# A change to a kernel

A Trainium2 kernel in Tile for eight cores. Each change is traced through the code before it is run; then its result is given, and at the end why.

## The inputs

From the reference program:

~~~python
D_MODEL = 1024
BATCH = 1
SEQ = 512
DEPTH = 2
N_A_LAYERS = DEPTH // 2
N_B_LAYERS = DEPTH - N_A_LAYERS
DN_ALPHA = (2.0 * DEPTH) ** 0.25
DN_BETA = (8.0 * DEPTH) ** -0.25
LN_EPS = 1e-5
FFN_DIM = int(math.ceil(8 * D_MODEL / 3 / 256)) * 256
SGU_HIDDEN = 4 * D_MODEL
SGU_HALF = SGU_HIDDEN // 2
SGU_GROUPS = 8
SGU_GROUP_DIM = SGU_HALF // SGU_GROUPS
SGU_CHUNK = 128
N_HEADS = 16
N_KV_GROUPS = 4
HEADS_PER_GROUP = N_HEADS // N_KV_GROUPS
HEAD_DIM = D_MODEL // N_HEADS
CMP_LEN = 32
CMP_STRIDE = 16
PHI_HIDDEN = 256
SEL_LEN = 64
SEL_TOP_N = 8
N_LOCAL_BLOCKS = 2
WINDOW = 512
NSA_Q_BLOCK = 32
N_KV_SLOTS = 6
REL_BUCKETS = 32
REL_MAX_DIST = 128
NEG = -1e30
kernel_name = 'yoco_gmlp_nsa_macaron_deepnorm'
_drawn_inputs = setup_float32
def setup_float32(seed: int = 0) -> dict:
    key = jax.random.key(0)
    ks = jax.random.split(key, 24)
    f32 = jnp.float32
    def nrm(k, shape, scale):
        return jax.random.normal(k, shape, f32) * scale
    kv_scale = jnp.array([1.0, DN_BETA, 1.0, DN_BETA, 1.0, DN_BETA], f32)[None, :, None]
    kv_w = (nrm(ks[13], (D_MODEL, N_KV_SLOTS, N_KV_GROUPS * HEAD_DIM), D_MODEL ** -0.5) * kv_scale)
    return {
        'x': nrm(ks[0], (BATCH, SEQ, D_MODEL), 1.0),
        'rel_table': nrm(ks[1], (REL_BUCKETS, N_HEADS), 0.5),
        'ln_g': 1.0 + nrm(ks[2], (DEPTH, 3, D_MODEL), 0.05),
        'ln_b': nrm(ks[3], (DEPTH, 3, D_MODEL), 0.02),
        'ffn_w1': nrm(ks[4], (DEPTH, 2, D_MODEL, FFN_DIM), D_MODEL ** -0.5),
        'ffn_w3': nrm(ks[5], (DEPTH, 2, D_MODEL, FFN_DIM), D_MODEL ** -0.5),
        'ffn_w2': nrm(ks[6], (DEPTH, 2, FFN_DIM, D_MODEL), DN_BETA * FFN_DIM ** -0.5),
        'sgu_w_in': nrm(ks[7], (N_A_LAYERS, D_MODEL, SGU_HIDDEN), D_MODEL ** -0.5),
        'sgu_ln_g': 1.0 + nrm(ks[8], (N_A_LAYERS, SGU_HALF), 0.05),
        'sgu_ln_b': nrm(ks[9], (N_A_LAYERS, SGU_HALF), 0.02),
        'sgu_w_s': nrm(ks[10], (N_A_LAYERS, SGU_GROUPS, SGU_CHUNK, SGU_CHUNK), 0.05),
        'sgu_b_s': 1.0 + nrm(ks[11], (N_A_LAYERS, SGU_GROUPS, SGU_CHUNK), 0.05),
        'sgu_w_out': nrm(ks[12], (N_A_LAYERS, SGU_HALF, D_MODEL), DN_BETA * SGU_HALF ** -0.5),
        'kv_w': kv_w.reshape(D_MODEL, N_KV_SLOTS * N_KV_GROUPS * HEAD_DIM),
        'cmp_pe': nrm(ks[14], (2, CMP_LEN, HEAD_DIM), 0.5),
        'cmp_w1': nrm(ks[15], (2, CMP_LEN * HEAD_DIM, PHI_HIDDEN), (CMP_LEN * HEAD_DIM) ** -0.5),
        'cmp_b1': nrm(ks[16], (2, PHI_HIDDEN), 0.02),
        'cmp_w2': nrm(ks[17], (2, PHI_HIDDEN, HEAD_DIM), PHI_HIDDEN ** -0.5),
        'nsa_w_qg': nrm(ks[18], (N_B_LAYERS, D_MODEL, N_HEADS * HEAD_DIM + 3 * N_HEADS), D_MODEL ** -0.5),
        'nsa_w_o': nrm(ks[19], (N_B_LAYERS, N_HEADS * HEAD_DIM, D_MODEL), DN_BETA * (N_HEADS * HEAD_DIM) ** -0.5),
    }
def setup_float32(seed=0):
    import zlib
    import numpy as np
    out = dict(_drawn_inputs(seed))
    spreads = {}
    factors = {'rel_table': 4.711,
     'sgu_ln_g': 21.43,
     'sgu_ln_b': 51.509,
     'sgu_b_s': 5.0,
     'cmp_b1': 24.036}
    for name, (base, spread) in spreads.items():
        noise = np.random.default_rng([zlib.crc32(name.encode()), seed]).standard_normal(out[name].shape)
        drawn = base * np.exp(spread * noise) if base else spread * noise
        out[name] = jnp.asarray(drawn.astype(out[name].dtype))
    for name, factor in factors.items():
        out[name] = (out[name] * factor).astype(out[name].dtype)
    return out
def setup_inputs():
    return {k: jnp.asarray(v).astype(jnp.bfloat16) for k, v in setup_float32(0).items()}
~~~

## The kernel

This version passes the check below. Parts that the changes do not touch are left out, as marked.

~~~python
import math
from contextlib import ExitStack
import ml_dtypes
import numpy as np
import concourse.bass as bass
from concourse import mybir
BF = mybir.dt.bfloat16
F32 = mybir.dt.float32
I32 = mybir.dt.int32
ACT = mybir.ActivationFunctionType
OP = mybir.AluOpType
AX = mybir.AxisListType
GROUPS = [list(range(8))]
ALPHA = 4.0 ** 0.25
EPS = 1e-5
NEG = -1e30
C8 = ("core_a", "core_b", "hbm")
NT = 3
KT = [(0, 128), (128, 128), (256, 96)]
def input_shard_spec():
    return {
        "ffn_w1": (None, None, None, C8),
        "ffn_w3": (None, None, None, C8),
        "ffn_w2": (None, None, C8, None),
        "sgu_ln_g": (None, C8),
        "sgu_ln_b": (None, C8),
        "sgu_w_s": (None, C8, None, None),
        "sgu_b_s": (None, C8, None),
        "sgu_w_out": (None, C8, None),
        "nsa_w_o": (None, C8, None),
    }
def _buckets():
    n = np.arange(512)
    nf = np.maximum(n, 1).astype(np.float32)
    large = 16 + (np.log(nf / np.float32(16)) / np.float32(math.log(8.0)) * np.float32(16)).astype(np.int32)
    return np.where(n < 16, n, np.minimum(large, 31))
def _onehot():
    oh = np.zeros((33, 1024), np.float32)
    bk = _buckets()
    for e in range(1024):
        d = 511 - e
        oh[bk[d] if d >= 0 else 32, e] = 1.0
    return oh.astype(ml_dtypes.bfloat16)
LAT = {"PE": 0.15, "ACT": 0.15, "DVE": 0.13, "POOL": 0.15, "SP": 0.0, "NET": 0.2}
PE_NS = 1.0 / 1.95e3
WARM_T0 = 0.6
EV_DVE = 400
PE_SUM = {(0, 0), (0, 3), (2, 0), (3, 3), (4, 0), (5, 2), (5, 3)}
POOL_LN = {(0, 2), (0, 3), (1, 0), (2, 2), (3, 0), (3, 2), (3, 3), (4, 0), (4, 2), (5, 0), (5, 1), (5, 2), (5, 3)}
T1 = 4
T2 = 0
T3 = 2
ORD = 0
ORDERS = (
    "f0 k0 x0 f1 k1 x1 p0 f2 k2 x2 t1 f3 k3 x3 c0 t2 a0 a1 a2 a3",
    "f0 k0 x0 f1 k1 x1 p0 t1 k2 k3 c0 t2 f2 x2 f3 x3 a0 a1 a2 a3",
    "f0 k0 x0 f1 k1 x1 f2 k2 x2 p0 t1 k3 c0 t2 f3 x3 a0 a1 a2 a3",
)
TAILS = ("t0 l0 l1 l2 l3", "l0 t0 l1 l2 l3", "l0 l1 t0 l2 l3", "l0 l1 l2 t0 l3", "l0 l1 l2 l3")
PSB = 1
WARM_COLS = 5000
HOLD = 47.0
EV_SPLIT = 1
X1 = 3
RATE = 0.22
PRI = {
    "a1p": -237, "a3": 40, "a3p": -86, "bias": 126, "c0": -46, "f00": -19, "f00p": 22, "f01": 25, "f01p": -61, "f02": 24,
    "f02p": -254, "f03": 102, "f03p": 89, "f10": 30, "f10p": 10, "f11p": 170, "f12": 558, "f13p": 164, "f20": -65, "f20p": -28,
    "f21": -32, "f21p": -21, "f22p": -221, "f23": 2, "f23p": 115, "f30": 217, "f30p": -216, "f31": 966, "f31p": -96, "f32": -89,
    "f32p": -58, "f33": -95, "f33p": 17, "k0": 133, "k1": 64, "k2": -72, "k3": 249, "p0": 71, "pre": 56, "si0": 95,
    "si1": -119, "si2": -146, "si3": 210, "so0": 206, "so1": -682, "so1p": -267, "so2": -32, "so2p": 62, "so3": -39, "so3p": -242,
    "t0": 89, "t1": -26, "t3": 51, "tab": 6, "x00": -103, "x02n": -279, "x03": -88, "x03n": 89, "x10": -461, "x10n": 29,
    "x11": -81, "x11n": 135, "x12": 47, "x13": 100, "x13n": 25, "x20": 17, "x20n": 113, "x21": 140, "x21n": -129, "x22": 59,
    "x22n": 89, "x23n": -28, "x30n": -39, "x31": 2, "x31n": 224, "x32": -718, "x32n": 223, "x33": -320, "x33n": 196, "x40": 196,
    "x41": 116, "x41n": -81, "x42": 127, "x42n": 126, "x43": -532, "x43n": -130, "x50": 348, "x50n": -511, "x51": -118, "x51n": -33,
    "x52": 97, "x52n": -179, "x53": 260, "x53n": 107,
}
class Buf:
    def __init__(self, pool, shape, dt, tag, bufs, space):
        self.pool, self.shape, self.dt, self.tag, self.bufs, self.space = pool, shape, dt, tag, bufs, space
        self.tile = None
        self.slot = 0
        self.nops = 0
        self.acc = {}
        self.live = False
    def t(self):
        if self.tile is None:
            if self.tag is None:
                self.tile = self.pool.tile(self.shape, self.dt, name=f"b{id(self) % 9973}_{len(Buf.made)}")
            else:
                tg = f"{self.tag}_{self.slot}"
                self.tile = self.pool.tile(self.shape, self.dt, name=tg, tag=tg, bufs=1)
            Buf.made.append(self)
        return self.tile
    def __getitem__(self, idx):
        return self.t()[idx]
    made = []
class Op:
    __slots__ = ("eng", "dur", "fn", "deps", "succ", "prio", "bufs", "ndep", "ready", "start", "fin", "ins", "kind", "gate", "on", "key", "lab", "cols")
class Sched:
    def __init__(self):
        self.ops = []
        self.lab = ""
        Buf.made = []
    def op(self, eng, dur, fn, r=(), w=(), kind=None):
        o = Op()
        o.eng, o.dur, o.fn, o.kind = eng, dur, fn, kind
        o.prio = len(self.ops)
        o.lab = self.lab
        o.key = o.prio + PRI.get(self.lab, 0)
        o.deps, o.succ, o.bufs, o.ins, o.gate, o.on = set(), [], [], None, None, None
        for acc, wr in [(a, False) for a in r] + [(a, True) for a in w]:
            b, k = acc if isinstance(acc, tuple) else (acc, None)
            if b not in o.bufs:
                o.bufs.append(b)
            pe = eng == "PE"
            for kk, (lw, rd) in list(b.acc.items()):
                if k is None or kk is None or kk == k:
                    if lw is not None:
                        o.deps.add(lw)
                    if wr:
                        o.deps.update(rd)
                elif b.space == "PS":
                    if lw is not None and (lw.eng == "PE") != pe:
                        o.deps.add(lw)
                    if wr:
                        o.deps.update(d for d in rd if (d.eng == "PE") != pe)
        for acc, wr in [(a, False) for a in r] + [(a, True) for a in w]:
            b, k = acc if isinstance(acc, tuple) else (acc, None)
            if wr:
                if k is None:
                    b.acc = {None: (o, set())}
                else:
                    b.acc[k] = (o, set())
            else:
                lw, rd = b.acc.get(k, (None, set()))
                rd.add(o)
                b.acc[k] = (lw, rd)
        o.deps.discard(o)
        for b in o.bufs:
            b.nops += 1
        for d in o.deps:
            d.succ.append(o)
        self.ops.append(o)
        return o
    def run(self, fast_until=9.0):
        INF = 1e18
        engs = ["PE", "ACT", "DVE", "POOL", "SP"]
        free = dict.fromkeys(engs, 0.0)
        free["ACT"] = 0.1
        free["POOL"] = 1.1
        pend = {e: [] for e in engs}
        slots = {}
        dma_free = 0.0
        load_next = 0.0
        hs = 2.0
        remaining = {}
        for o in self.ops:
            o.ndep = len(o.deps)
            o.ready = 0.0
            for b in o.bufs:
                remaining[b] = b.nops
        order = []
        def push(o):
            for e in (["ACT", "DVE"] if o.eng == "EV" else [o.eng]):
                pend[e].append(o)
        for o in self.ops:
            if o.ndep == 0:
                push(o)
        bank = {}
        def avail(o, e):
            t = o.ready
            if e != "PE":
                for b in o.bufs:
                    if b.space == "PS":
                        for e2, f in bank.get(b, {}).items():
                            if e2 != e:
                                t = max(t, f + LAT[e2])
            for b in o.bufs:
                if b.tag is None or b.live:
                    continue
                fr = slots.setdefault((id(b.pool), b.tag), [(0.0, k) for k in range(b.bufs)])
                if not fr:
                    return INF
                t = max(t, min(fr)[0])
            return t
        n = len(self.ops)
        done = 0
        while done < n:
            best = None
            for e in engs:
                if not pend[e]:
                    continue
                if e == "SP":
                    o = min(pend[e], key=lambda o: o.prio)
                    a = avail(o, e)
                    c = (max(a, free[e], load_next, dma_free - 2.2, o.gate or 0.0), o.key, e, o)
                else:
                    av = [(avail(o, e), o) for o in pend[e]]
                    m = min(a for a, _ in av)
                    if m >= INF:
                        continue
                    t = max(free[e], m)
                    o = min((o for a, o in av if a <= t + 1e-9), key=lambda o: o.key + (EV_DVE if o.eng == "EV" and e == "DVE" else 0))
                    if o.eng == "EV":
                        oth = "DVE" if e == "ACT" else "ACT"
                        if max(free[oth], avail(o, oth)) < t - 1e-9:
                            continue
                    c = (t, o.key, e, o)
                if c[0] >= INF:
                    continue
                if best is None or c[:2] < best[:2]:
                    best = c
            if best is None:
                raise RuntimeError("scheduler stuck: " + str({e: len(p) for e, p in pend.items()}))
            t, _, e, o = best
            for p in pend.values():
                if o in p:
                    p.remove(o)
            o.start, o.on = t, e
            dur = o.dur[e] if isinstance(o.dur, dict) else o.dur
            for b in o.bufs:
                if b.tag is not None and not b.live:
                    fr = slots[(id(b.pool), b.tag)]
                    b.slot = min(fr)[1]
                    fr.remove(min(fr))
                    b.live = True
            if o.kind == "load" and e != "SP":
                d0 = max(dma_free, t + 1.05)
                dma_free = d0 + dur
                o.fin = dma_free + 0.9
                free[e] = t + 0.65
            elif o.kind == "load":
                d0 = max(dma_free, t + 1.05)
                dma_free = d0 + dur
                o.fin = dma_free + 0.9
                free[e] = t + 0.62
                load_next = t + (0.0 if t < fast_until else dur * 0.36 / RATE)
            elif o.kind == "net":
                trig = max(t, hs)
                d0 = max(dma_free, trig + 0.42)
                dma_free = d0 + dur
                o.fin = dma_free + 0.3
                free[e] = trig + 0.16
                hs = max(free[e] + 0.4, dma_free) + 0.27
            else:
                o.fin = t + dur
                free[e] = o.fin
                if e == "POOL":
                    hs = max(hs, o.fin + 0.67)
            lat = LAT[e]
            for b in o.bufs:
                if b.space == "PS" and e != "PE":
                    bank.setdefault(b, {})[e] = o.fin
            for b in o.bufs:
                remaining[b] -= 1
                if remaining[b] == 0 and b.tag is not None:
                    slots[(id(b.pool), b.tag)].append((o.fin + lat, b.slot))
            for s in o.succ:
                s.ndep -= 1
                s.ready = max(s.ready, o.fin + (0.0 if (s.eng == e and e == "PE") else lat))
                if s.ndep == 0:
                    push(s)
            order.append(o)
            done += 1
        order.sort(key=lambda o: (o.start, o.prio))
        return order
def kernel(tc, ins, outs):
    nc = tc.nc
    pid = nc.partition_id()
    with ExitStack() as es:
        W = es.enter_context(tc.sbuf_pool(name="weights", bufs=1))
        SB = es.enter_context(tc.sbuf_pool(name="work", bufs=2))
        PS = es.enter_context(tc.psum_pool(name="ps", bufs=2))
        K = Kern(tc, nc, ins, outs[0], pid, W, SB, PS)
        K.build()
        K.emit()
class Kern:
    def __init__(self, tc, nc, ins, out, pid, W, SB, PS):
        self.tc, self.nc, self.ins, self.out, self.pid = tc, nc, ins, out, pid
        self.W, self.SB, self.PS = W, SB, PS
        self.s = Sched()
        self.hold = 0.0
        self.V, self.S, self.T, self.G = nc.vector, nc.scalar, nc.tensor, nc.gpsimd
    def wb(self, shape, dt=BF, tag=None, bufs=1):
        return Buf(self.W, shape, dt, tag, bufs, "SB")
    def sb(self, tag, shape, dt=BF, bufs=2):
        return Buf(self.SB, shape, dt, tag, bufs, "SB")
    def ps(self, tag, shape=(128, 512), dt=F32):
        tag, n = ("ot", 2 - PSB) if tag == "ot" else ("m", 5 + PSB)
        return Buf(self.PS, list(shape), dt, tag, n, "PS")
    def load(self, buf, dst, src, nbytes, run=1024, key=None, eng="SP"):
        def fn(e):
            return (self.nc.sync if eng == "SP" else self.nc.scalar).dma_start(out=dst(), in_=src)
        eff = 1.0 if run >= 512 else 512.0 / run
        o = self.s.op(eng, nbytes * eff / 0.36e6, fn, w=[(buf, key)], kind="load")
        o.gate = self.hold
        return o
    def mm(self, steps, n, r, w, cols=None):
        def fn(e):
            i = None
            for (o, l, rh, st, sp) in steps:
                i = self.T.matmul(o(), l(), rh(), start=st, stop=sp)
            return i
        o = self.s.op("PE", len(steps) * max(n * PE_NS + 0.001, 0.026 if cols is None else 0.061), fn, r=r, w=w)
        o.cols = len(steps) * (n if cols is None else cols)
        return o
    def tr(self, steps, n, r, w, cols=None):
        def fn(e):
            i = None
            for (o, a, idt) in steps:
                i = self.T.transpose(o(), a(), idt())
            return i
        o = self.s.op("PE", len(steps) * max(n * PE_NS + 0.001, 0.026 if cols is None else 0.061), fn, r=r, w=w)
        o.cols = len(steps) * (n if cols is None else cols)
        return o
    def dve(self, n, fn, r, w, rate=1):
        return self.s.op("DVE", 0.07 + n / 960.0 / rate, lambda e: fn(self.V), r=r, w=w)
    def act(self, n, fn, r, w, psum=True):
        return self.s.op("ACT", (0.05 if psum else 0.095) + n / 1200.0, lambda e: fn(self.S), r=r, w=w)
    def evac(self, n, dst, src, r, w, scale=None, eng="EV"):
        def fn(e):
            if e == "ACT":
                if scale is None:
                    return self.S.copy(dst(), src())
                return self.S.activation(dst(), src(), ACT.Copy, scale=float(scale))
            if scale is None:
                return self.V.tensor_copy(dst(), src())
            return self.V.tensor_scalar(out=dst(), in0=src(), scalar1=float(scale), scalar2=None, op0=OP.mult)
        return self.s.op(eng, {"ACT": 0.05 + n / 1200.0, "DVE": 0.07 + n / 960.0}, fn, r=r, w=w)
    def flex(self, dur, fa, fv, r, w):
        return self.s.op("EV", dur, lambda e: fa(self.S) if e == "ACT" else fv(self.V), r=r, w=w)
    def net(self, dst, dst_ap, src, src_ap, nbytes, stream, **pat):
        def fn(e):
            d, a = dst_ap(), src_ap()
            with self.tc.collective(replica_groups=GROUPS, shared_outs=[d], sems=1, stream=stream) as cc:
                (sem,) = cc.sems
                inc = cc.remote_dma_broadcast_einops(d, a, remote_sem=sem, **pat)
                cc.wait_inc(sem, inc, acquire=[d])
        return self.s.op("POOL", nbytes * 8 / 0.36e6, fn, r=[src], w=[dst], kind="net")
    def emit(self):
        order = self.warm(self.s.run())
        tc = self.tc
        E = mybir.EngineType
        info = mybir.DependencyInfo(mybir.DependencyClass.Sync, mybir.DependencyReason.SCHED_ONLY)
        pes = []
        with tc.manual_schedule(engines={E.PE, E.DVE, E.Activation, E.Pool, E.SP}):
            for o in order:
                i = o.fn(o.on)
                o.ins = i
                if o.on == "PE":
                    if o.kind != "fill":
                        pes.append(o)
                elif o.kind == "load" and o.start > 9.0:
                    g = None
                    for p in reversed(pes):
                        if p.fin + 0.2 <= o.start:
                            g = p
                            break
                    if g is not None:
                        tc.add_manual_dep(i.ins, g.ins.ins.name, info, reason="pace loads")
    def warm(self, order):
        n = [0]
        def fn(e):
            n[0] += 1
            return self.T.matmul(
                self.fill[:, 0:128], self.zw[:, 0:128], self.zw[:, 0:128], start=n[0] == 1, stop=n[0] == 1,
                skip_group_check=n[0] > 1,
            )
        out, t, hist = [], WARM_T0, []
        step = 128 * PE_NS
        for o in order:
            if o.on == "PE":
                gap = o.start - t
                while hist and hist[0][0] < o.start - 3.4:
                    hist.pop(0)
                have = sum(c for _, c in hist)
                if gap > 0.12 and have < WARM_COLS:
                    for j in range(int(gap * 0.8 / step)):
                        f = Op()
                        f.on, f.eng, f.kind, f.fn, f.start, f.prio, f.fin = "PE", "PE", "fill", fn, t + j * step, -1, t + (j + 1) * step
                        out.append(f)
                        hist.append((f.start, 128))
                t = o.fin
                hist.append((o.start, o.cols))
        out += order
        out.sort(key=lambda o: (o.start, o.prio))
        return out
    def build(self):
        self.const()
        self.start()
        self.load_ffn(0)
        self.table(ACT.Silu if T1 else ACT.Gelu)
        self.load_small()
        self.load_sgu()
        self.load_cmp()
        self.load_ffn(1)
        N = range(4)
        self.hX, self.res, self.hL = [None] * 4, [None] * 4, [None] * 4
        def lab(n):
            self.s.lab = n
        for q in N:
            if q and q == T1:
                self.table(ACT.Gelu)
            if q == 0:
                lab("t0")
                self.xt(0)
                lab("tr")
                self.res_prep()
            if q == 0:
                for i in range(1, 4):
                    lab(f"t{i}")
                    self.spread(i, self.res[i])
            lab(f"f0{q}")
            a = self.ffn(0, q)
            lab("pre")
            if q == 0:
                self.vec_prep()
            if q == 1:
                self.sgu_prep()
            lab(f"x0{q}")
            self.exchange(q, a, 0)
        if T1 == 4:
            self.table(ACT.Gelu)
        lab("")
        A = [None] * 4
        for q in range(5):
            if q < 4:
                lab(f"si{q}")
                A[q] = self.sgu_in(q)
            if q == 0:
                lab("bias")
                self.bias_prep()
                self.hold = HOLD
                self.load_kv()
                self.load_ffn(2)
                self.load_cw()
                self.load_attn()
                self.load_ffn(3)
            if q > 0:
                lab(f"so{q - 1}")
                a = self.sgu_out(q - 1, *A[q - 1])
                lab(f"x1{q - 1}")
                self.exchange(q - 1, a, 1)
        for q in N:
            if q == T2:
                self.table(ACT.Silu)
            lab(f"f1{q}")
            a = self.ffn(1, q)
            lab(f"x2{q}")
            self.exchange(q, a, 2)
        for w in ORDERS[ORD].split() + TAILS[T3].split():
            k, q = w[:-1], int(w[-1])
            lab({"f": "f2", "x": "x3", "l": "f3"}.get(k, k) + str(q))
            if k == "f":
                A[q] = self.ffn(2, q)
            elif k == "k":
                self.kv(q)
            elif k == "x":
                self.exchange(q, A[q], 3)
            elif k == "p":
                self.cmp_prep()
            elif k == "c":
                self.compress()
            elif k == "t":
                self.table((ACT.Silu, ACT.Gelu, ACT.Exp)[q])
            elif k == "a":
                a = self.attn(q)
                lab(f"x4{q}")
                self.exchange(q, a, 4)
            else:
                a = self.ffn(3, q)
                lab(f"x5{q}")
                self.exchange(q, a, 5, gather=False)
                self.store(q)
    def const(self):
        nc = self.nc
        self.ident = self.wb([128, 128])
        self.zw, self.zwb = self.W.tile([128, 256], BF, name="zw"), Buf(None, None, None, None, 1, "X")
        self.onesm, self.ones1 = self.wb([128, 128]), self.wb([128, 128])
        self.s.op("DVE", 0.1, lambda e: self.V.memset(self.ones1[:], 1.0), w=[self.ones1])
        self.s.op(
            "POOL", 0.4,
            lambda e: self.G.affine_select(
                out=self.ident[:], in_=self.ones1[:], pattern=[[1, 128]], compare_op=OP.is_equal, fill=0.0, base=0,
                channel_multiplier=-1,
            ),
            r=[self.ones1], w=[self.ident],
        )
        self.aident = self.wb([128, 128])
        self.dve(
            128, lambda V: V.tensor_scalar(out=self.aident[:], in0=self.ident[:], scalar1=ALPHA, scalar2=None, op0=OP.mult),
            [self.ident], [self.aident],
        )
        self.fill = self.PS.tile([128, 256], F32, name="fill", tag="fill", bufs=1)
        self.s.op("DVE", 0.1, lambda e: self.V.memset(self.zw[:], 0.0), w=[self.zwb])
        self.s.op("DVE", 0.1, lambda e: self.V.memset(self.onesm[:], 1.0 / 1024), w=[self.onesm])
    def table(self, func):
        if not hasattr(self, "tab"):
            self.tab, self.gd = Buf(None, None, None, None, 1, "X"), self.wb([128, 1])
        self.func, self.s.lab = func, "tab"
        self.s.op("ACT", 1.4, lambda e: self.S.activation(self.gd[:], self.zw[:, 0:1], func), r=[self.zwb], w=[self.gd, self.tab])
    def start(self):
        x, pid = self.ins["x"], self.pid
        self.x = [self.sb("fin", [128, 8, 1024], BF, 1)]
        self.xo = self.wb([64, 1024])
        self.load(self.x[0], lambda: self.x[0][:, 0, :], x[0, 0:128, :], 262144, 2048)
    def load_x2(self):
        x, pid = self.ins["x"], self.pid
        for h in range(4):
            self.load(self.xo, lambda h=h: self.xo[16 * h:16 * h + 16, :], x[0, bass.ds(pid * 16 + 128 * h, 16), :], 32768, 2048, key=h)
    def load_ffn(self, n):
        l, k = divmod(n, 2)
        if n == 0:
            self.w13, self.w2 = [], []
        w = self.wb([128, 8, 704], BF, "w13", 3)
        w2 = self.wb([128, 3, 1024], BF, "w2", 3)
        self.w13.append(w)
        self.w2.append(w2)
        ng = 2 if n == 0 else 4
        for i, (h, m3, nm) in enumerate((h, m3, nm) for m3, nm in ((0, "ffn_w1"), (1, "ffn_w3")) for h in range(ng)):
            if n == 0 and i == X1:
                self.load_x2()
            if True:
                sl = slice(8 // ng * h, 8 // ng * (h + 1))
                self.load(
                    w, lambda w=w, sl=sl, m3=m3: w[:, sl, m3 * 352:m3 * 352 + 352],
                    self.ins[nm][l, k, sl.start * 128:sl.stop * 128, :].rearrange("(c p) f -> p c f", p=128),
                    90112 * 8 // ng, 704, key=(m3, h), eng="ACT" if n == 0 and h == 0 else "SP",
                )
        if n == 0 and X1 == 4:
            self.load_x2()
        for j, (o, m) in enumerate(KT):
            self.load(w2, lambda j=j, m=m: w2[0:m, j, :], self.ins["ffn_w2"][l, k, o:o + m, :], m * 2048, 2048, key=j)
    def load_small(self):
        ins, pid, nc = self.ins, self.pid, self.nc
        self.rows = self.wb([102, 128])
        R = self.rows
        self.load(R, lambda: R[0:48, :], ins["ln_g"][:, :, :].rearrange("a b (c p) -> (a b c) p", p=128), 12288, 256, key=0)
        self.load(R, lambda: R[48:96, :], ins["ln_b"][:, :, :].rearrange("a b (c p) -> (a b c) p", p=128), 12288, 256, key=1)
        self.load(R, lambda: R[96:98, :], ins["sgu_ln_g"][0, :].rearrange("(c p) -> c p", p=128), 512, 256, key=2)
        self.load(R, lambda: R[98:100, :], ins["sgu_ln_b"][0, :].rearrange("(c p) -> c p", p=128), 512, 256, key=3)
        self.load(
            R, lambda: R[100:102, :], ins["cmp_b1"][bass.ds(pid % 2, 1), :].rearrange("k (c p) -> (k c) p", p=128), 512, 256, key=4
        )
    def load_sgu(self):
        ins, pid, nc = self.ins, self.pid, self.nc
        self.wu, self.wv = self.wb([128, 8, 256]), self.wb([128, 8, 256])
        win = ins["sgu_w_in"]
        for w, off in ((self.wv, 2048), (self.wu, 0)):
            for h in range(4):
                self.load(
                    w, lambda w=w, h=h: w[:, 2 * h:2 * h + 2, :],
                    win[0, h * 256:(h + 1) * 256, bass.ds(pid * 256 + off, 256)].rearrange("(c p) f -> p c f", p=128),
                    131072, 512, key=h,
                )
        self.ws, self.bsrow = self.wb([128, 128]), self.wb([1, 128])
        self.load(self.ws, lambda: self.ws[:], ins["sgu_w_s"][0, 0, :, :], 32768, 256)
        self.load(self.bsrow, lambda: self.bsrow[:], ins["sgu_b_s"][0, :, :], 256, 256)
        self.wso = self.wb([128, 2, 1024])
        for j in range(2):
            self.load(self.wso, lambda j=j: self.wso[:, j, :], ins["sgu_w_out"][0, j * 128:(j + 1) * 128, :], 262144, 2048, key=j)
    def load_kv(self):
        ins, pid, nc = self.ins, self.pid, self.nc
        self.kvw = self.wb([128, 8, 5, 64])
        g64 = (pid // 2) * 64
        for j, o in enumerate([(pid % 2) * 256, 512, 1024, 768, 1280]):
            self.load(
                self.kvw, lambda j=j: self.kvw[:, :, j, :],
                ins["kv_w"][:, bass.ds(g64 + o, 64)].rearrange("(c p) f -> p c f", p=128), 131072, 128, key=j,
            )
    def load_cmp(self):
        ins, pid, nc = self.ins, self.pid, self.nc
        self.oneh, self.relc, self.valid = self.wb([33, 1024]), self.wb([33, 2]), self.wb([128, 1], F32)
        od = nc.inline_tensor(_onehot(), name="oneh_d")
        vd = nc.inline_tensor((np.arange(128) >= 31).astype(np.float32).reshape(128, 1), name="valid_d")
        self.load(self.oneh, lambda: self.oneh[:], od[:], 67584, 2048)
        self.load(self.valid, lambda: self.valid[:], vd[:], 8192, 512)
        self.s.op("DVE", 0.1, lambda e: self.V.memset(self.relc[32:33, :], NEG), w=[(self.relc, 1)])
        self.load(self.relc, lambda: self.relc[0:32, :], ins["rel_table"][:, bass.ds(pid * 2, 2)], 2048, 512, key=0)
    def load_cw(self):
        ins, pid, nc = self.ins, self.pid, self.nc
        self.cw1, self.cw2, self.perow = self.wb([128, 16, 256]), self.wb([128, 2, 64]), self.wb([16, 128])
        own = bass.ds(pid % 2, 1)
        for q in range(8):
            self.load(
                self.cw1, lambda q=q: self.cw1[:, 2 * q:2 * q + 2, :],
                ins["cmp_w1"][own, q * 256:(q + 1) * 256, :].rearrange("k (l p) f -> p (k l) f", p=128), 131072, 512, key=q,
            )
        self.load(self.cw2, lambda: self.cw2[:], ins["cmp_w2"][own, :, :].rearrange("k (j p) f -> p (k j) f", p=128), 32768, 128)
        self.load(
            self.perow, lambda: self.perow[:], ins["cmp_pe"][own, :, :].rearrange("k (l a) d -> (k l) (a d)", a=2), 4096, 256
        )
    def load_attn(self):
        ins, pid, nc = self.ins, self.pid, self.nc
        self.wqg, self.wo = self.wb([128, 8, 134]), self.wb([128, 1024])
        self.load(
            self.wqg, lambda: self.wqg[:, :, 0:128],
            ins["nsa_w_qg"][0, :, bass.ds(pid * 128, 128)].rearrange("(c p) f -> p c f", p=128), 262144, 256, key=0,
        )
        self.load(
            self.wqg, lambda: self.wqg[:, :, 128:134],
            ins["nsa_w_qg"][0, :, bass.ds(pid * 6 + 1024, 6)].rearrange("(c p) f -> p c f", p=128), 32768, 128, key=1,
        )
        self.load(self.wo, lambda: self.wo[:], ins["nsa_w_o"][0, :, :], 262144, 2048)
    def xt(self, q):
        hx = self.sb(f"h{q}", [128, 8, 128], BF, 1)
        self.hX[q] = hx
        px = self.ps("ff", (128, 8, 128), BF)
        self.tr(
            [
                (lambda c=c: px[:, c, :], lambda c=c: self.x[0][:, 0, c * 128:(c + 1) * 128], lambda: self.ident[:])
                for c in range(8)
            ],
            128, r=[self.x[0], self.ident], w=[px],
        )
        for g in range(2):
            self.evac(
                512, lambda g=g: hx[:].rearrange("p r (t c) -> p c (r t)", c=8)[:, 4 * g:4 * g + 4],
                lambda g=g: px[:, 4 * g:4 * g + 4, :], r=[px], w=[(hx, g)],
            )
    def res_prep(self):
        po = self.ps("o", (128, 8, 64), BF)
        self.tr(
            [
                (lambda c=c: po[:, c, :], lambda c=c: self.xo[:, c * 128:(c + 1) * 128], lambda: self.ident[0:64, 0:64])
                for c in range(8)
            ],
            64, r=[self.xo, self.ident], w=[po],
        )
        for q in range(4):
            y = self.sb(f"y{q}", [128, 16, 8], BF, 2)
            self.evac(128, lambda y=y: y[:].rearrange("p t c -> p c t"), lambda q=q: po[:, :, q * 16:(q + 1) * 16], r=[po], w=[y])
            self.res[q] = y
    def rhs(self, hx, c):
        return hx[:].rearrange("p r (t c) -> p (r t) c", c=8)[:, :, c]
    def vec_prep(self):
        self.vt, self.vtf, self.vg = self.wb([128, 102]), self.wb([128, 102], F32), self.wb([128, 102], F32)
        pv = self.ps("pt", (128, 102), BF)
        self.tr([(lambda: pv[:], lambda: self.rows[:], lambda: self.ident[0:102, 0:102])], 102, r=[self.rows, self.ident], w=[pv])
        self.dve(102, lambda V: V.tensor_copy(self.vt[:], pv[:]), r=[pv], w=[self.vt])
        self.dve(102, lambda V: V.tensor_copy(self.vtf[:], self.vt[:]), r=[self.vt], w=[self.vtf])
        self.dve(
            102, lambda V: V.tensor_scalar(out=self.vg[:], in0=self.vt[:], scalar1=0.375, scalar2=None, op0=OP.mult),
            r=[self.vt], w=[self.vg],
        )
    def exchange(self, q, snd, ln, gather=True):
        pe, pool = (ln, q) in PE_SUM, (ln, q) in POOL_LN
        r8 = self.sb(f"r8_{q}", [128, 8, 128], BF, 1)
        self.net(
            r8, lambda: r8[:], snd, lambda: snd[:].rearrange("p s c t -> p s (c t)"), 32768, f"s{q}",
            rearrange="R p S f -> S p R f",
        )
        zz, res = self.sb("zz", [128, 8, 2, 16], BF, 2), self.res[q]
        if pe:
            zp = self.ps("o")
            self.mm(
                [(lambda: zp[:, 0:128], lambda: self.aident[:], lambda: res[:].rearrange("p t c -> p c t"), True, False)],
                128, [res, self.aident], [zp],
            )
            self.mm(
                [(lambda: zp[:, 0:128], lambda: self.ident[:], lambda s=s: r8[:, s], False, s == 7) for s in range(8)],
                128, [r8, self.ident], [zp],
            )
            self.evac(
                128, lambda: zz[:, :, 0, :], lambda: zp[:, 0:128].rearrange("p (c t) -> p c t", t=16), [zp], [(zz, 0)],
            )
            self.act(
                128, lambda S: S.activation(zz[:, :, 1, :], zp[:, 0:128].rearrange("p (c t) -> p c t", t=16), ACT.Square),
                [zp], [(zz, 1)],
            )
        else:
            self.vsum(r8, zz, res)
        st = self.ps("pt")
        self.mm(
            [
                (lambda: st[:, 0:32], lambda: self.onesm[:], lambda c=c: zz[:, c].rearrange("p a t -> p (a t)"), c == 0, c == 7)
                for c in range(8)
            ],
            32, r=[zz, self.onesm], w=[st],
        )
        msq, var = self.sb("msq", [128, 16], F32, 2), self.sb("var", [128, 16], F32, 2)
        self.act(16, lambda S: S.activation(msq[:], st[:, 0:16], ACT.Square), [st], [msq])
        self.dve(
            16,
            lambda V: V.scalar_tensor_tensor(
                out=var[:], in0=st[:, 16:32], scalar=EPS, in1=msq[:], op0=OP.add, op1=OP.subtract
            ),
            [st, msq], [var],
        )
        mu = self.sb("mu", [128, 16], F32, 2)
        if pool:
            self.act(16, lambda S: S.copy(mu[:], st[:, 0:16]), [st], [mu])
        rstd = self.rsqrt(var, [128, 16])
        self.s.lab = f"x{ln}{q}n"
        zc, zg, zr = (self.sb(k, [128, 8, 16], F32, 2) for k in ("zc", "zg", "zr"))
        two = lambda fn, r, w: self.s.op("POOL", 0.39, lambda e: fn(self.G), r=r, w=w) if pool else self.dve(128, fn, r, w)
        two(
            lambda V: V.tensor_tensor(
                out=zc[:], in0=zz[:, :, 0, :], in1=(mu if pool else st)[:, 0:16].unsqueeze(1).to_broadcast([128, 8, 16]), op=OP.subtract
            ),
            [zz, mu if pool else st], [zc],
        )
        two(
            lambda V: V.tensor_tensor(
                out=zg[:], in0=zc[:], in1=self.vg[:, ln * 8:ln * 8 + 8].unsqueeze(2).to_broadcast([128, 8, 16]), op=OP.mult
            ),
            [zc, self.vg], [zg],
        )
        self.dve(
            128,
            lambda V: V.tensor_tensor(out=zr[:], in0=zg[:], in1=rstd[:].unsqueeze(1).to_broadcast([128, 8, 16]), op=OP.mult),
            [zg, rstd], [zr],
        )
        y = self.sb(f"y{q}", [128, 16, 8], BF, 2)
        self.dve(
            128,
            lambda V: V.tensor_tensor(
                out=y[:].rearrange("p t c -> p c t"), in0=zr[:], in1=self.vt[:, 48 + ln * 8:56 + ln * 8].unsqueeze(2).to_broadcast([128, 8, 16]), op=OP.add
            ),
            [zr, self.vt], [y],
        )
        self.res[q] = y
        if not gather:
            return
        self.spread(q, y)
    def spread(self, q, y):
        hn = self.sb(f"h{q}", [128, 8, 128], BF, 1)
        self.net(
            hn, lambda: hn[:], y, lambda: y[:].rearrange("p t c -> p (t c)"), 32768, f"s{q}", repeat="R p f -> S p R f"
        )
        self.hX[q] = hn
# ... lines 733 to 809 left out
    def ffn(self, n, q):
        silu = self.func == ACT.Silu
        hid, hx = self.sb("hid", [128, 3, 128], BF, 2), self.hX[q]
        w13, w2 = self.w13[n], self.w2[n]
        first = n == 0 and q == 0
        def glu(dst, key, m, pf, N, N0):
            sx = self.sb("sx", [128, 256], F32, 3)
            if silu:
# ... lines 818 to 828 left out
            self.dve(
                N, lambda V: V.tensor_tensor(out=dst(), in0=sx[0:m, 0:N], in1=pf[0:m, N0:N0 + N], op=OP.mult), [sx, pf], [key]
            )
        def body():
# ... lines 833 to 1075 left out
    def compress(self):
# ... lines 1077 to 1102 left out
        self.net(cr, lambda: cr[:], cs, lambda: cs[:], 8192, "c", repeat="R p f -> S p R f")
        g2 = (self.pid // 2) * 2
        vT = self.wb([64, 32])
        self.dve(
            32, lambda V: V.tensor_copy(self.kcT[:], cr[:, bass.ds(g2, 1), :].rearrange("p r f -> p (r f)")), [cr], [self.kcT]
        )
        self.dve(
            32, lambda V: V.tensor_copy(vT[:], cr[0:64, bass.ds(g2 + 1, 1), :].rearrange("p r f -> p (r f)")), [cr], [vT]
        )
        pt = self.ps("pt", (32, 64), BF)
        self.tr([(lambda: pt[:], lambda: vT[:], lambda: self.ident[0:64, 0:64])], 64, [vT, self.ident], [pt])
        self.dve(64, lambda V: V.tensor_copy(self.vz[0:31, 64:128], pt[0:31, :]), [pt], [self.vz])
    def bias_prep(self):
# ... lines 1116 to 1124 left out
        for a in range(2):
            dr = self.nc.dram_tensor(f"skew{a}", [128 * 1024], BF)
            drb = Buf(None, None, None, None, 1, "D")
            self.s.op(
                "SP", 0.8,
                lambda e, dr=dr, a=a: self.nc.sync.dma_start(
                    out=dr[:].rearrange("(a p f) -> a p f", a=1, f=1024), in_=ue[a:a + 1, :].unsqueeze(1).to_broadcast([1, 128, 1024])
# ... lines 1132 to 1134 left out
            self.s.op(
                "SP", 0.8,
                lambda e, dr=dr, a=a: self.nc.sync.dma_start(
                    out=self.TB[a][:], in_=dr[127:127 + 128 * 1023].rearrange("(p f) -> p f", f=1023)[:, 0:896]
# ... lines 1139 to 1141 left out
    def attn(self, ti):
# ... lines 1143 to 1195 left out
        P = {}
        for a in range(2):
            sets = [[1, 2]] if 2 * n <= 512 else [[1], [2]]
            for bs in sets:
                sp = self.ps("s")
                steps = []
                for x, b in enumerate(bs):
                    K = (self.KS, self.KW)[b - 1]
# ... lines 1204 to 1229 left out
        D = []
        for a in range(2):
# ... lines 1232 to 1252 left out
            for b in (1, 2):
# ... lines 1254 to 1265 left out
                self.mm(
                    [
                        (
                            lambda ot=ot: ot[:, 0:128],
                            lambda kb=kb, b=b, a=a: self.VZ[:, kb, b - 1, 64 - 64 * a:192 - 64 * a],
                            lambda kb=kb, PT=PT: PT[:, kb * 128:(kb + 1) * 128],
                            a == 0 and b == 1 and kb == 0, False,
                        )
                        for kb in range(nb)
# ... lines 1275 to 1290 left out
        OT = self.sb("OT", [128, 128], BF, 2)
        self.evac(128, lambda: OT[:], lambda: ot[:, 0:128], [ot], [OT])
        return self.project([(lambda c: self.wo[:, c * 128:(c + 1) * 128], lambda: OT[:], [OT, self.wo])], None)
    def store(self, q):
        yt = self.res[q]
        py, yo, fin = self.ps("o", (16, 8, 128), BF), self.sb("yo", [16, 1024], BF, 2), self.sb("fin", [16, 8, 1024], BF, 1)
# ... lines 1297 to 1306 left out
        self.s.op(
            "SP", 0.75,
            lambda e: self.nc.sync.dma_start(
                out=self.out[0, q * 128:(q + 1) * 128, :].rearrange("(r t) f -> t r f", t=16), in_=fin[:]
# ... lines 1311 to 1314 left out
~~~

## The check

Each version is built for the chip and then run in the instruction-level simulator with its race detector on. The run must end, and the outputs must be finite and agree with the reference within bounds. A version can fail by a data race, a semaphore race, a deadlock, NaN or inf, wrong values, a read of memory that it has not written, or a refusal by the build. The simulator fills memory that was never written with NaN and refuses most reads of bytes that still belong to an earlier tile. Tile gives a tile its slot at its first write; tiles of one tag take their slots in the order in which the code first writes them, while other ready work may be reordered; a deadlock over slots is found when the kernel is built. The race detector takes semaphore waits and drains, with what follows from them, as order. Queue order serves between TensorE's matmuls and transposes, except in the row-tile case below; on another engine it does not order a compute instruction's write after an earlier compute instruction's read, whatever the distance. It also counts as data races, when nothing orders them, two engines on one PSUM bank and 32-partition quadrant, reads included; two matmuls from different row tiles of one tiling mode into one bank and quadrant; and two Pool instructions in which different Q7 cores both read or both write the same 16 partitions, the cores being counted from each operand's start partition. A wait on an engine's compute instruction covers its earlier compute instructions. Most reads of SBUF or PSUM bytes last written under another tensor's name are refused, padding included.

## Change 1, to the kernel above

~~~diff
--- before.py
+++ after.py
@@ -61,7 +61,7 @@
 WARM_COLS = 5000
 HOLD = 47.0
 EV_SPLIT = 1
-X1 = 3
+X1 = 0
 RATE = 0.22
 PRI = {
     "a1p": -237, "a3": 40, "a3p": -86, "bias": 126, "c0": -46, "f00": -19, "f00p": 22, "f01": 25, "f01p": -61, "f02": 24,
@@ -507,8 +507,10 @@
         self.load(self.x[0], lambda: self.x[0][:, 0, :], x[0, 0:128, :], 262144, 2048)
     def load_x2(self):
         x, pid = self.ins["x"], self.pid
-        for h in range(4):
-            self.load(self.xo, lambda h=h: self.xo[16 * h:16 * h + 16, :], x[0, bass.ds(pid * 16 + 128 * h, 16), :], 32768, 2048, key=h)
+        self.load(
+            self.xo, lambda: self.xo[:].rearrange("(h t) f -> h t f", h=4),
+            x[0, :, :].rearrange("(h n) f -> h n f", h=4)[:, bass.ds(pid * 16, 16), :], 131072, 2048,
+        )
     def load_ffn(self, n):
         l, k = divmod(n, 2)
         if n == 0:
@@ -528,8 +530,6 @@
                     self.ins[nm][l, k, sl.start * 128:sl.stop * 128, :].rearrange("(c p) f -> p c f", p=128),
                     90112 * 8 // ng, 704, key=(m3, h), eng="ACT" if n == 0 and h == 0 else "SP",
                 )
-        if n == 0 and X1 == 4:
-            self.load_x2()
         for j, (o, m) in enumerate(KT):
             self.load(w2, lambda j=j, m=m: w2[0:m, j, :], self.ins["ffn_w2"][l, k, o:o + m, :], m * 2048, 2048, key=j)
     def load_small(self):
~~~

### Trace

1. The hunks in order.
 - `X1 = 3` becomes `X1 = 0`, which moves the call of `load_x2` inside `load_ffn(0)`.
 - `load_x2` replaces four loads of `self.xo` (SBUF `[64, 1024]` bf16, untagged, keys 0 to 3) with one load under key None. Its destination is a 3-D view of the tile, its source a 3-D view of `x`.
 - The `X1 == 4` branch is removed.
 - No PSUM bank, pool tag or explicit semaphore is named.

2. Does `X1 = 0` still call the load exactly once? For n = 0, ng = 2 and i runs 0, 1, 2, 3. The test `i == X1` holds at i = 0 only, ahead of the first w1 load. For n = 1, 2 and 3 the `n == 0` half fails. The removed branch needed X1 equal to 4, so it was dead both before and after. One call remains, in `load_ffn(0)`, long before `res_prep` is built.

3. Does the key change lose an edge? With key None, `b.acc = {None: (o, set())}`. `res_prep` reads with `r=[self.xo, self.ident]`, also key None, so `kk == k` and the load enters `o.deps`. One producer replaces four. Tile generates the hardware wait from the accesses it tracks, and the printed scheduler edge is complete. Three fewer ops shift every later `o.prio` by three; the tile is untagged, so `xo` has no slot contest.

4. The source. `x[0]` is `[512, 1024]`; `(h n) f` with h = 4 gives n = 128. The slice `ds(pid * 16, 16)` covers n = 0..15 for pid 0, 48..63 for pid 3 and 112..127 for pid 7, always inside 128. Element (h, t) is row 128h + 16·pid + t, the row that the old load h put at its t. The count is 4·16·1024 elements, 131072 bytes, as the load states. DRAM has no partition rule, so this side closes.

5. The destination. `self.xo[:].rearrange("(h t) f -> h t f", h=4)` has shape [4, 16, 1024], equal to the source. In the flat reading its steps are: h 16 rows, t 1 row, f 1 element. Under that reading (0, 0) is partition 0, (1, 5) is partition 21 and (3, 15) is partition 63, the same places as the old slices `16 * h:16 * h + 16`. Each old slice had its partitions in dim 0 alone; here t, a later dim, steps whole partitions.

6. Is a later dim allowed to step partitions in an SBUF-side DMA pattern? The Trainium skill's DMA page says that such a pattern builds and runs but mis-addresses: the partition comes from dim 0 only, and later steps move inside that partition's row. It exempts a destination walked through a DGE shape register; nothing printed makes this one such. Here dim 0 selects partitions 0, 16, 32 and 48. Step t adds 1024 elements, 2048 bytes. Trip t = 0 fills the tile's row; t = 1 starts at byte 2048, past the row; t = 15 covers bytes 30720 to 32767. So 60 of the 64 rows of x land outside `xo`, in neighbouring allocations on four partitions.

7. Could h and t fold back into one dim of 64 partitions? Numerically they could, since 16 rows is 16 times one row. The source cannot fold h with n, because its h step is 128 rows against 16 read. Whether the builder folds the destination alone, or refuses it, is not shown, so this remains an open escape.

8. Who reads the missed rows? `res_prep` transposes `self.xo[:, c * 128:(c + 1) * 128]` for c = 0..7 over all 64 partitions. No other printed line writes `xo`. With dim-0 addressing, partitions 1 to 15, 17 to 31, 33 to 47 and 49 to 63 are unwritten at that read. The result feeds `self.res[q]` and, through `spread`, later exchanges. The overrun also touches other tiles' bytes in partitions 0, 16, 32 and 48, where weight loads run unordered with it; the tile addresses are not printed.

9. Remaining: the outer count of 4 limits the transfer to at most four engines, which costs time only. The load stays on `nc.sync`, with no cast, and the 2048-byte runs are far below the descriptor limit.

10. Weighing: everything but the destination view closes. The view breaks the dim-0 rule, and the certain consequence under that rule is a read of unwritten `xo` partitions, ahead of a possible overlap with weights. The forecast is a failure by an unwritten read or out-of-bounds access, tempered by the chance that the view is folded or addressed flat, in which case every row lands correctly.

Verdict before the run: it reads memory that it has not written, or goes out of bounds (chance of passing: 36 in 100).

### Result

The version read memory that it had not written, or went out of bounds.

~~~text
concourse.bass_interp.WorkerFailure: Worker process crashed during simulation: 1 (exit code 1), 2 (exit code 1), 3 (exit code 1), 4 (exit code 1), 5 (exit code 1), 6 (exit code 1), 7 (exit code 1), 8 (exit code 1)
Worker 1 raised ValueError: b7406_7_130: access pattern [[16384, 4], [1, 16384]] at element offset 0, with 2-byte elements, spans bytes [0, 32768) of each partition, counted from the tensor's first byte there, but the tensor's bytes there are [0, 2048). On trn2 a run past the end does not wrap into the next partition: it lands on whatever is allocated after the tensor in the same one. Keep the access inside the tensor, or allocate one tensor that covers the whole range
(The other workers' errors are in this exception's `raised`, and on stderr.)
~~~

## Trying a fix

Step 6 found it: worker 1's `[[16384, 4], [1, 16384]]` is h over four partitions with t and f run together, so bytes [0, 32768) meet `xo`'s [0, 2048). One load can have t alone in dim 0 and h inside the row; `res_prep` must then follow.

~~~diff
--- before.py
+++ after.py
@@ -504,11 +504,11 @@
         x, pid = self.ins["x"], self.pid
         self.x = [self.sb("fin", [128, 8, 1024], BF, 1)]
-        self.xo = self.wb([64, 1024])
+        self.xo = self.wb([16, 4, 1024])
         self.load(self.x[0], lambda: self.x[0][:, 0, :], x[0, 0:128, :], 262144, 2048)
     def load_x2(self):
         x, pid = self.ins["x"], self.pid
         self.load(
-            self.xo, lambda: self.xo[:].rearrange("(h t) f -> h t f", h=4),
-            x[0, :, :].rearrange("(h n) f -> h n f", h=4)[:, bass.ds(pid * 16, 16), :], 131072, 2048,
+            self.xo, lambda: self.xo[:],
+            x[0, :, :].rearrange("(h n) f -> n h f", h=4)[bass.ds(pid * 16, 16), :, :], 131072, 2048,
         )
     def load_ffn(self, n):
@@ -624,8 +624,11 @@
         self.tr(
             [
-                (lambda c=c: po[:, c, :], lambda c=c: self.xo[:, c * 128:(c + 1) * 128], lambda: self.ident[0:64, 0:64])
-                for c in range(8)
+                (
+                    lambda c=c, h=h: po[:, c, 16 * h:16 * h + 16], lambda c=c, h=h: self.xo[:, h, c * 128:(c + 1) * 128],
+                    lambda: self.ident[0:16, 0:16],
+                )
+                for c in range(8) for h in range(4)
             ],
-            64, r=[self.xo, self.ident], w=[po],
+            16, r=[self.xo, self.ident], w=[po],
         )
         for q in range(4):
~~~

The load now fills 16 partitions of 8192 bytes, all inside `xo`, and 32 transposes put row t of block h at column 16h + t of `po`, which the four evacuations read as before. Every output run is 16 elements, even and word-aligned, and all inputs start at partition 0. The tile takes 6144 more bytes per partition; the total with left-out tiles is not known. The modelled order also shifts. Both risks look small. Chance of passing: 88 in 100.

The patched version was refused by the build.

~~~text
RuntimeError: scheduler stuck: {'PE': 6, 'ACT': 0, 'DVE': 0, 'POOL': 0, 'SP': 0}
~~~

### A second try, on top of the first

The first try's cause is neither confirmed nor refuted: the build stopped before the simulation. `scheduler stuck` is raised in `Sched.run` when every pending op has `avail` at INF. Six PE ops wait for a slot; no other engine has a pending op. Likely they want tag "m", whose 5 + PSB = 6 slots live buffers then hold. The failing version got through this greedy planner with the same ops and edges. The first patch changed one planning input: `tr` gives the old eight transposes 8 · (64/1950 + 0.001) = 0.27, but 32 short ones 32 · 0.026 = 0.83. `cols` stays 512. That shift changes which buffers take slots first. The planner needs its earlier input back; restoring `dur` on this op leaves the 32 transposes, the limits and every dependency alone, whereas more PSUM slots are not available.

~~~diff
--- before.py
+++ after.py
@@ -622,5 +622,5 @@
     def res_prep(self):
         po = self.ps("o", (128, 8, 64), BF)
-        self.tr(
+        o = self.tr(
             [
                 (
@@ -632,4 +632,5 @@
             16, r=[self.xo, self.ident], w=[po],
         )
+        o.dur = 8 * (64 * PE_NS + 0.001)
         for q in range(4):
             y = self.sb(f"y{q}", [128, 16, 8], BF, 2)
~~~

`dur` is read only in `run`, after `res_prep` has set it, so slots and order should equal those of the failing version, which reached the simulator. The waits that the data needs come from tracked accesses, so a low estimate cannot remove one of them. What stays open is what the first try never reached: 6144 more bytes per partition, and the 16-column transposes into `po`. Their indices match the four evacuations, so the remaining risk is small. Chance of passing: 88 in 100.

The patched version passed the check.

The run confirms both patches together; the patched version was not run on a chip. The patch cures the addressing fault and keeps one load and `X1 = 0`. The second patch, alone new in this run, gets the plan past `scheduler stuck`. Not shown are which tag ran out and that the order equals the failing version's. Given up are 6144 bytes per partition and the planner's own estimate: 32 transposes are priced at 0.27 instead of 0.83.

## Why change 1 failed

In an SBUF-side DMA pattern only dim 0 selects partitions; later dims run on inside the partition. The Trainium skill's DMA page states it, with an exemption only for a destination walked through a DGE shape register, and the simulator's message reports the resulting run past the tensor's bytes. Before the change, each slice `self.xo[16 * h:16 * h + 16, :]` had its 16 partitions in dim 0 and one row in each.

The first repair met a second fault, in the kernel's own planner. `Sched.run` is greedy: it places ops by modelled time and key, gives a buffer its slot at its first op and frees it only after its last. A changed `dur` can therefore let buffers take slots in an order that leaves none for the ops that would free one, though no dependency changed. Restoring that one duration let the build finish.

A chip would be harmed by the original fault: by that page such a DMA runs and writes into whatever is allocated after the tensor in the same partition, leaving the other 60 partitions of `xo` unwritten. Not run on a chip.

The trace in hindsight. The forecast was right, and step 6 decided it. Steps 7 and 10 kept open a fold of the destination or flat addressing; the reported pattern settles that neither happened. Step 8 looked at the read in `res_prep` of unwritten partitions; the run stopped on the DMA's own access pattern, so that read and the possible overlap with weight tiles were not run. The patched version has neither, since its load fills all of the reshaped `xo` and stays inside it. Step 2 holds: the patched version keeps one call, at i = 0. Step 3's shift by three is not true of every op after the merged load: the three weight loads at i = 0, 1 and 2, which the call now precedes, move up by one. The first try's forecast named the shift in the modelled order but weighed it too lightly.

To carry over. When several SBUF loads are merged into one through a rearranged view, write out its [step, count] list and check that only dim 0 moves across partitions, the shape-register case aside, and that the later dims stay within the tensor's own bytes in each partition. Where the kernel plans its own slots, also check what a repair does to the modelled durations.
